# A change to a kernel

A Trainium2 kernel in raw Bass. Each change is traced through the code before it is run; then its result is given, and at the end why.

## The inputs

From the reference program:

~~~python
D_MODEL = 1024
BATCH = 1
SEQ = 512
DEPTH = 1
HEAD_DIM = 64
N_HEADS_TOTAL = D_MODEL // HEAD_DIM
A_HEADS = N_HEADS_TOTAL // 4
B_HEADS = 3 * N_HEADS_TOTAL // 8
C_HEADS = N_HEADS_TOTAL - A_HEADS - B_HEADS
C_KV_HEADS = 2
C_GROUP = C_HEADS // C_KV_HEADS
A_QK_DIM = HEAD_DIM // 2
A_V_DIM = HEAD_DIM
MOBA_BLOCK = 256
MOBA_TOPK = 3
MOBA_QCHUNK = 32
WINDOW = 128
DENSE_QBLOCK = 128
ALIBI_MAX = 8.0
A_Q_W = A_HEADS * 2 * A_QK_DIM
A_K_W = A_HEADS * 2 * A_QK_DIM
A_V_W = A_HEADS * A_V_DIM
B_W = B_HEADS * HEAD_DIM
C_Q_W = C_HEADS * HEAD_DIM
C_KV_W = C_KV_HEADS * HEAD_DIM
IN_WIDTH = A_Q_W + A_K_W + A_V_W + 3 * B_W + C_Q_W + 2 * C_KV_W
MIX_WIDTH = A_V_W + B_W + C_Q_W
PEER_HEADS = 8
PEER_NKEYS = 128
PEER_N = PEER_NKEYS * PEER_NKEYS
PEER_TOPK = 16
PEER_QDIM = 256
PEER_CHUNK = 128
N_MOD = 6
EPS = 1e-6
kernel_name = "hymba_diff_moba_swa_peer_adaln"
_drawn_inputs = setup_inputs
def setup_inputs(seed: int = 0) -> dict:
    key = jax.random.key(seed)
    ks = jax.random.split(key, 20)
    f32 = jnp.float32
    D = D_MODEL
    def nrm(k, shape, scale):
        return jax.random.normal(k, shape, f32) * scale
    return {
        "x": nrm(ks[0], (BATCH, SEQ, D), 1.0),
        "c": nrm(ks[1], (BATCH, D), 1.0),
        "norm1_g": 1.0 + nrm(ks[2], (DEPTH, D), 0.02),
        "norm2_g": 1.0 + nrm(ks[3], (DEPTH, D), 0.02),
        "w_ada": nrm(ks[4], (DEPTH, D, N_MOD * D), 0.5 * D ** -0.5),
        "b_ada": nrm(ks[5], (DEPTH, N_MOD * D), 0.02),
        "w_in": nrm(ks[6], (DEPTH, D, IN_WIDTH), D ** -0.5),
        "w_out": nrm(ks[7], (DEPTH, MIX_WIDTH, D), MIX_WIDTH ** -0.5),
        "lam_q1": nrm(ks[8], (DEPTH, A_QK_DIM), 0.1),
        "lam_k1": nrm(ks[9], (DEPTH, A_QK_DIM), 0.1),
        "lam_q2": nrm(ks[10], (DEPTH, A_QK_DIM), 0.1),
        "lam_k2": nrm(ks[11], (DEPTH, A_QK_DIM), 0.1),
        "subln_g": 1.0 + nrm(ks[12], (DEPTH, A_V_DIM), 0.02),
        "sinks": nrm(ks[13], (DEPTH, C_HEADS), 0.5),
        "peer_wq": nrm(ks[14], (DEPTH, D, PEER_HEADS * PEER_QDIM), D ** -0.5),
        "peer_keys": nrm(ks[15], (DEPTH, PEER_HEADS, 2, PEER_NKEYS, PEER_QDIM // 2), (PEER_QDIM // 2) ** -0.5),
        "peer_u": nrm(ks[16], (DEPTH, PEER_N, D), D ** -0.5),
        "peer_v": nrm(ks[17], (DEPTH, PEER_N, D), (PEER_HEADS * PEER_TOPK) ** -0.5),
        "final_g": 1.0 + nrm(ks[18], (D,), 0.02),
    }
def setup_inputs(seed=0):
    import zlib
    import numpy as np
    out = dict(_drawn_inputs(seed))
    spreads = {}
    factors = {'norm1_g': 8.0,
     'norm2_g': 8.0,
     'b_ada': 3.997,
     'lam_q1': 64.0,
     'lam_k1': 64.0,
     'lam_q2': 6.187,
     'lam_k2': 8.0,
     'subln_g': 8.0,
     'sinks': 64.0,
     'peer_wq': 3.691,
     'peer_keys': 3.719,
     'peer_u': 4.102,
     'peer_v': 3.717,
     'final_g': 8.142}
    for name, (base, spread) in spreads.items():
        noise = np.random.default_rng([zlib.crc32(name.encode()), seed]).standard_normal(out[name].shape)
        drawn = base * np.exp(spread * noise) if base else spread * noise
        out[name] = __import__('jax').numpy.asarray(drawn.astype(out[name].dtype))
    for name, factor in factors.items():
        out[name] = (out[name] * factor).astype(out[name].dtype)
    return out
~~~

## The kernel

This version passes the check below. Parts that the changes do not touch are left out, as marked.

~~~python
import numpy as np
import concourse.bass as bass
from concourse import mybir
from contextlib import ExitStack
P = 128
D, S = 1024, 512
KD = D // P
NT = S // P
HD = 64
NA, NB, NCH = 4, 6, 6
CG = NCH // 2
NHEADS = NA + NB + NCH
QK_TILES, V_COLS = 14, 768
IN_TILES = QK_TILES + V_COLS // P
PH, TOPK, NKEYS = 8, 16, 128
NCHUNK = NKEYS
GT = 1
DT = S - GT * P
GB = 32
AHEAD = 8
EPS = 1e-6
LAM_INIT = 0.8 - 0.6
MASKED = -1e30
SLOPES = [2.0 ** (-8.0 * n / NHEADS) for n in range(1, NHEADS + 1)]
def head_plan():
    plan = []
    for h in range(NA):
        maps = [(h // 2, 2 + h // 2, 64 * (h % 2) + 32 * m, 32) for m in range(2)]
        plan.append(("A", maps, 32 ** -0.5, SLOPES[NCH + h], h * HD, None))
    for h in range(NB):
        plan.append(("B", [(4 + h // 2, 7 + h // 2, 64 * (h % 2), 64)], 64 ** -0.5,
                     SLOPES[NCH + NA + h], 256 + h * HD, None))
    for h in range(NCH):
        kv = h // CG
        plan.append(("C", [(10 + h % CG, 13, 64 * kv, 64)], 64 ** -0.5, SLOPES[h], 640 + kv * HD, h))
    return plan
def peer_block_kernel(nc, x, c_col, norm1_col, w_ada, b_ada, w_in, w_out, lam_vecs, subln_row, sinks_row,
                      norm2_row, wq, keys_t, peer_u, peer_v, u_t, final_row, out):
    f32, u32, f32r = mybir.dt.float32, mybir.dt.uint32, mybir.dt.float32r
    ALU, ACT, AX = mybir.AluOpType, mybir.ActivationFunctionType, mybir.AxisListType.X
    ctx = ExitStack()
    with ctx:
        def sb(name, shape, dt=f32):
            return ctx.enter_context(nc.sbuf_tensor(name, shape, dt))
        def sem(name):
            return ctx.enter_context(nc.semaphore(name))
        base = -(-nc.sbuf_base // 32) * 32
        slab = sb("slab", [P, 184 * 256])
        def at(name, kib, shape, dt=f32):
            return nc.alloc_sbuf_tensor_at(name, shape, dt, offset=base + int(kib * 1024))
# ... lines 51 to 64 left out
        a_act = at("a_act", 20, [P, AHEAD, DT])
        y0 = at("y0", 32, [P, D])
        g_in = at("g_in", 36, [P, 2, DT // GB, 4, GB])
        cols = at("cols", 36, [P, 3, DT])
        v_raw = at("v_raw", 48, [P, 2, D])
# ... lines 70 to 76 left out
        g_out = [at("g_out0", 112, [P, P, GB]), at("g_out1", 140, [P, P, GB])]
        hot_j = at("hot_j", 128, [P, 2, 4, P])
        hot_i = at("hot_i", 132, [P, 2, 4, P])
# ... lines 80 to 102 left out
        MAPS = NA + NHEADS
# ... lines 104 to 118 left out
        iota16 = sb("iota16", [P, TOPK])
        iota_k = sb("iota_k", [P, NKEYS])
        stage = sb("stage", [P, 4], u32)
        four = sb("four", [P, 2, 4])
        dots = sb("dots", [P, 2])
        act_g = sb("act_g", [P, 2])
        wgt = sb("wgt", [P, 2])
        late = v_sb[:, :, :].rearrange("p t c -> p (t c)")
# ... lines 127 to 140 left out
        bank = {n: ctx.enter_context(nc.psum_tensor("bank_" + n, [P, 512], f32))
# ... lines 142 to 157 left out
        s_a1, s_hT, s_qk, s_v = sem("mod_cols_ready"), sem("hT_ready"), sem("qk_ready"), sem("v_ready")
# ... lines 159 to 166 left out
        s_stg, s_clear = sem("staged"), sem("slots_cleared")
        s_dot, s_dgelu, s_wgt, s_acc = sem("row_dots"), sem("row_gelus"), sem("row_weights"), sem("row_sums")
        s_hhi, s_hlo = sem("h_hi_ready"), sem("h_lo_ready")
        s_u, s_v = [sem("u_loaded0"), sem("u_loaded1")], [sem("v_loaded0"), sem("v_loaded1")]
        s_uhi, s_ulo, s_vhi, s_vlo = sem("u_hi_ready"), sem("u_lo_ready"), sem("v_hi_ready"), sem("v_lo_ready")
        s_a, s_gelu, s_pw, s_whi, s_w = sem("a_done"), sem("gelu_done"), sem("w_product"), sem("w_hi"), sem("w_ready")
        s_yv = sem("v_product_done")
        s_g = [sem("gates_loaded0"), sem("gates_loaded1")]
        s_four = sem("four_ready")
        s_j, s_i, s_gm, s_gt = sem("hot_j_ready"), sem("hot_i_ready"), sem("gates_made"), sem("gates_taken")
        s_gst = [sem("gates_stored0"), sem("gates_stored1")]
        s_x2, s_f2, s_fs, s_res = sem("x2_ready"), sem("x2_squares"), sem("x2_std"), sem("result_ready")
        gates = nc.dram_tensor("gates", [DT // GB, P, NCHUNK, GB], f32).ap()
        y_bank = [[bank["S0"], bank["S1"]], [bank["S2"], bank["T0"]], [bank["T1"], bank["G"]]]
        def after(eng, s, n):
            if isinstance(n, int) and n < 1:
                return
            eng.wait_ge(s, n)
        def within(i, last=NCHUNK - 1):
            return not isinstance(i, int) or i <= last
        def chunk_loop(eng, body, looped=(1, 14)):
            turns = NCHUNK // AHEAD
            for t in range(looped[0]):
                for c in range(AHEAD):
                    body(t * AHEAD + c, c)
            with eng.Fori(*looped) as t:
                for c in range(AHEAD):
                    body(t * AHEAD + c, c)
            for t in range(looped[1], turns):
                for c in range(AHEAD):
                    body(t * AHEAD + c, c)
        def over(i, c, n):
            return i // n if isinstance(i, int) else (i - c) // n + c // n
        def gate_blocks(eng, tile, body):
            if tile == 0:
                for b in range(4):
                    body(b, b % 2)
            else:
                with eng.Fori(2 * tile, 2 * tile + 2) as two:
                    for b in range(2):
                        body(2 * two + b, b)
        tally = {}
        def done(eng, ins, s):
            tally[s.name] = tally.get(s.name, 0) + 1
            ins.then_inc(s, 1)
            eng.wait_ge(s, tally[s.name])
        plan = head_plan()
        JOBS = [(i, j) for i in range(NT) for j in range(NHEADS)]
# ... lines 215 to 217 left out
        ADA_ORDER = [1, 0, 2, 4, 3, 5]
        ADA_HALVES = [(s, b) for s in ADA_ORDER for b in range(2)]
        N = len(JOBS)
        def key_tiles(i, j):
            return range(max(0, i - 1), i + 1) if plan[j][0] == "C" else range(i + 1)
        block = ctx.enter_context(nc.Block())
        @block.tensor
        def _(pe):
            def take(b, key):
                if fillings[b]:
                    pe.wait_ge(free[b], fillings[b])
                fillings[b] += 1
                turn[key] = (b, fillings[b])
                return bank[b]
            def emptied(key):
                b, n = turn[key]
                pe.wait_ge(free[b], n)
# ... lines 235 to 253 left out
            def mod_row(n):
                ps = take("G", ("row", n))
                pe.wait_ge(s_accd, n + 1)
                pe.matmul(ps[:, :], ones[:, :], mod_acc[:, n % 2, :], start=True, stop=False)
                pe.matmul(ps[:, :], ones[0:1, :], b_half[0:1, n % 2, :], start=False, stop=True)\
                    .then_inc(full["G"], 1)
# ... lines 260 to 286 left out
            def scores(J):
                i, j = JOBS[J]
                kt = key_tiles(i, j)
                for m, (qt, kk, part, rows) in enumerate(plan[j][1]):
                    b = f"S{maps_done[0] % 3}"
                    maps_done[0] += 1
                    ps = take(b, ("s", first_map[J] + m))
                    pe.matmul(ps[:, 0:len(kt) * P], qkT[part:part + rows, qt, i * P:i * P + P],
                              qkT[part:part + rows, kk, kt[0] * P:(kt[-1] + 1) * P],
                              start=True, stop=True).then_inc(full[b], 1)
            def transpose_probs(J):
                i, j = JOBS[J]
                b = f"T{J % 2}"
                ps = take(b, ("pT", J))
                if plan[j][0] == "A":
                    pe.wait_ge(s_comb, i * NA + j + 1)
                else:
                    pe.wait_ge(s_exp, first_map[J] + 1)
                for n, kt in enumerate(key_tiles(i, j)):
                    mm = pe.transpose(ps[:, n * P:n * P + P], Sb[:, first_map[J] % 4, n * P:n * P + P], ident[:, :])
                mm.then_inc(full[b], 1)
# ... lines 308 to 359 left out
            def key_scores(e):
                emptied(("q", e))
                for i in range(NT):
                    ps = take(kb[i], ("sc", e // 4, i)) if e % 4 == 0 else bank[kb[i]]
                    mm = pe.matmul(ps[:, (e % 4) * P:(e % 4) * P + P], qT[:, e % 3, i * P:i * P + P], keys[:, e, :],
                                   start=True, stop=True)
                    if e % 4 == 3:
                        mm.then_inc(full[kb[i]], 1)
                if e % 4 != 3:
                    mm.then_inc(s_qTu, 1)
# ... lines 370 to 381 left out
                if e >= 1:
                    key_scores(e - 1)
            key_scores(2 * PH - 1)
            def a_chunk(i, c):
                if not within(i):
                    return
                ps = bank[f"O{c % 2}"]
                after(pe, s_gelu, i - 1)
                pe.wait_ge(s_uhi, i + 1)
                pe.wait_ge(s_ulo, i + 1)
                q = c % 2
                for k in range(KD):
                    kk = slice(k * P, k * P + P)
                    pe.matmul(ps[:, 0:DT], u_hi[:, q, kk], h_hi[:, k, :], start=(k == 0), stop=False)
                    pe.matmul(ps[:, 0:DT], u_hi[:, q, kk], h_lo[:, k, :], start=False, stop=False)
                    mm = pe.matmul(ps[:, 0:DT], u_lo[:, q, kk], h_hi[:, k, :], start=False, stop=(k == KD - 1))
                mm.then_inc(s_a, 1)
            for i in range(NT):
                b, n = turn[("sc", 3, i)]
                pe.wait_ge(free[b], n)
            for k in range(KD):
                pe.wait_ge(s_hlo, k + 1)
                pe.wait_ge(s_hhi, k + 1)
            for i in range(AHEAD):
                a_chunk(i, i)
            for tile in range(NT - GT):
                ps = take("G", ("cols", tile))
                pe.wait_ge(s_idx, tile + 1)
                for n, m in enumerate((key_f[:, tile + GT, 0, :], key_f[:, tile + GT, 1, :], gate[:, tile + GT, :])):
                    mm = pe.transpose(ps[:, n * P:n * P + P], m, ident[:, :])
                mm.then_inc(full["G"], 1)
                def block_gates(tb, parity):
                    for b in range(GB // 4):
                        B = tb * (GB // 4) + b
                        ps = bank[f"T{b % 2}"]
                        after(pe, s_gt, B - 1)
                        pe.wait_ge(s_j, B + 1)
                        pe.wait_ge(s_i, B + 1)
                        for tok in range(4):
                            mm = pe.matmul(ps[:, tok * P:tok * P + P], hot_j[:, b % 2, tok, :], hot_i[:, b % 2, tok, :],
                                           start=True, stop=True)
                        mm.then_inc(s_gm, 1)
                gate_blocks(pe, tile, block_gates)
            emptied(("cols", NT - GT - 1))
            pe.wait_ge(s_gt, DT // 4)
            def v_chunk(i, c):
                pe.wait_ge(s_w, i + 1)
                pe.wait_ge(s_vlo, i + 1)
                q = c % 2
                first, last = isinstance(i, int) and i == 0, isinstance(i, int) and i == NCHUNK - 1
                for t in range(NT - GT):
                    tt = slice(t * P, t * P + P)
                    for n, (w, v) in enumerate(((w_hi, v_hi), (w_hi, v_lo), (w_lo, v_hi))):
                        for half in range(2):
                            mm = pe.matmul(y_bank[t][half][:, :], w[:, q, tt], v[:, q, half * 512:half * 512 + 512],
                                           start=(first and n == 0), stop=(last and n == 2))
                mm.then_inc(s_yv, 1)
            def both(i, c):
                v_chunk(i, c)
                a_chunk(i + AHEAD, c)
            chunk_loop(pe, both, (1, 15))
        def taken(eng, key):
            b, n = turn[key]
            eng.wait_ge(full[b], n)
            return bank[b]
        def emptied(eng, key):
            b, n = turn[key]
            eng.wait_ge(free[b], n)
        def half_used(eng, n):
            if n < 3:
                eng.wait_ge(s_modu, n + 1)
            else:
                taken(eng, "mod_cols" if n == 3 else ("row", n))
        def freeing(key):
            return free[turn[key][0]]
        def pv_done(eng, J):
            i, j = JOBS[J]
            if j % 8 == 7:
                taken(eng, ("o", i, j // 8))
            else:
                eng.wait_ge(s_pv, J + 1 - (J + 1) // 8)
        def map_bufs_free(eng, m):
            if m >= 4:
                J = max(a for a in range(N) if first_map[a] <= m - 4)
                taken(eng, ("pT", J))
        @block.sync
        def _(sp):
            def ada(n):
                s, b = ADA_HALVES[n]
                if n >= 2:
                    sp.wait_ge(s_accd, n - 1)
                    half_used(sp, n - 2)
                dst = ring_a[:, 4 * (n % 2):4 * (n % 2) + 4, :].rearrange("p a b -> p (a b)")
                at = s * D + b * 512
                sp.dma_start(dst.rearrange("p (k c) -> p k c", k=KD),
                             w_ada[:, at:at + 512].rearrange("(k p) c -> p k c", p=P)).then_inc(s_ada[n % 2], 16)
                sp.dma_start(b_half[0:1, n % 2, :], b_ada[0:1, at:at + 512]).then_inc(s_ada[n % 2], 16)
            def win(e):
                if e >= 8:
                    b, n = turn[("qk", e - 8)]
                    sp.wait_ge(full[b], n)
                sp.dma_start(ring_w[:, e % 8, :], w_in[e]).then_inc(s_win[e % 8], 16)
# ... lines 484 to 506 left out
            sp.dma_start(g1_row[:, :], final_row.partition_broadcast(P)).then_inc(s_fin, 16)
            def load_u(i, c):
                if within(i):
                    after(sp, s_ulo, i - 1)
                    sp.dma_start(u_raw[:, c % 2, :], u_t[bass.ds(i, 1)].rearrange("o p d -> p (o d)"))\
                      .then_inc(s_u[c % 2], 16)
            def load_v(i, c):
                if within(i):
                    after(sp, s_vlo, i - 1)
                    sp.dma_start(v_raw[:, c % 2, :], peer_v[bass.ds(i * P, P), :]).then_inc(s_v[c % 2], 16)
            def load_g(q, parity):
                if within(q, NCHUNK // 4 - 1):
                    after(sp, s_pw, 4 * (q - 1))
                    sp.dma_start(g_in[:, parity, :, :, :].rearrange("p b i t -> p b (i t)"),
                                 gates[:, :, bass.ds(4 * q, 4), :].rearrange("b p i t -> p b (i t)"))\
                      .then_inc(s_g[parity], 16)
            for e in (13, 14, 15):
                b, n = turn[("q", e)]
                sp.wait_ge(full[b], n)
            for i in range(AHEAD + 2):
                load_u(i, i)
            for tile in range(NT - GT):
                def store_gates(tb, parity):
                    sp.wait_ge(s_gt, (tb + 1) * (GB // 4))
                    sp.dma_start(gates[bass.ds(tb, 1)].rearrange("o p i t -> p (o i t)"),
                                 g_out[parity][:, :, :].rearrange("p i t -> p (i t)")).then_inc(s_gst[parity], 16)
                gate_blocks(sp, tile, store_gates)
            for parity in range(2):
                sp.wait_ge(s_gst[parity], 16 * (DT // GB // 2))
            sp.wait_ge(s_idx, NT)
            for q in range(2):
                load_g(q, q)
                load_v(q, q)
            def loads(i, c):
                load_v(i + 2, c)
                load_u(i + AHEAD + 2, c)
                if c % 4 == 3:
                    load_g(over(i, c, 4) + 2, c // 4)
            chunk_loop(sp, loads)
            for i in range(NT):
                sp.wait_ge(s_res, i + 1)
# ... lines 548 to 550 left out
        def _(pool):
# ... lines 552 to 567 left out
            for k in range(KD):
                emptied(pool, ("h2T", k))
                pool.wait_ge(s_hhi, k + 1)
                pool.tensor_tensor(h_lo[:, k, :], hT[:, k, GT * P:S], h_hi[:, k, :].bitcast(f32), ALU.subtract)\
                    .then_inc(s_hlo, 1)
            def split_u(i, c):
                if not within(i):
                    return
                pool.wait_ge(s_uhi, i + 1)
                pool.tensor_tensor(u_lo[:, c % 2, :], u_raw[:, c % 2, :], u_hi[:, c % 2, :].bitcast(f32),
                                   ALU.subtract).then_inc(s_ulo, 1)
            for i in range(AHEAD):
                split_u(i, i)
            for tile in range(NT - GT):
                emptied(pool, ("cols", tile))
                def hot_second(tb, parity):
                    for b in range(GB // 4):
                        B = tb * (GB // 4) + b
                        after(pool, s_gm, B - 1)
                        pool.sem_inc(s_clear, 1)
                        pool.tensor_copy(four[:, b % 2, :], cols[:, 1, bass.ds(tb * GB + 4 * b, 4)]).then_inc(s_four, 1)
                        pool.wait_ge(s_four, B + 1)
                        pool.sem_inc(s_clear, 1)
                        for tok in range(4):
                            ins = pool.tensor_scalar(hot_j[:, b % 2, tok, :], iota_k[:, :],
                                                     four[:, b % 2, tok:tok + 1], None, ALU.is_equal)
                        ins.then_inc(s_j, 1)
                gate_blocks(pool, tile, hot_second)
            def gather(n, c):
                if not within(n):
                    return
                if not isinstance(n, int) or n >= 4:
                    pool.wait_ge(s_dot, n - 3)
                    pool.sem_inc(s_clear, 1)
                    pool.wait_ge(s_acc, n - 3)
                    pool.sem_inc(s_clear, 1)
                pool.tensor_copy(stage[:, c % 4:c % 4 + 1], eidx[:, bass.ds(n, 1)]).then_inc(s_stg, 1)
                pool.wait_ge(s_stg, n + 1)
                pool.sem_inc(s_clear, 1)
                for table, slot in ((peer_u, 2 * (c % 4)), (peer_v, 2 * (c % 4) + 1)):
                    pool.indirect_dma_start(rows[slot][:, :], None, table[:, :],
                                            bass.IndirectOffsetOnAxis(stage[:, c % 4:c % 4 + 1], 0))\
                        .then_inc(s_got[slot], 16)
            pool.wait_ge(s_idx, NT)
            for parity in range(2):
                pool.wait_ge(s_gst[parity], 16 * (DT // GB // 2))
            gather(0, 0)
            gather(1, 1)
            def split_and_gather(i, c):
                split_u(i + AHEAD, c)
                gather(i + 2, c + 2)
            chunk_loop(pool, split_and_gather)
        @block.scalar
        def _(act):
# ... lines 622 to 657 left out
            def take_pT(J):
                n = len(key_tiles(*JOBS[J])) * P
                ps = taken(act, ("pT", J))
                if J >= 2:
                    pv_done(act, J - 2)
                act.activation(pT[:, J % 2, 0:n], ps[:, 0:n], ACT.Copy).then_inc(freeing(("pT", J)), 1)
# ... lines 664 to 688 left out
            def take_scores(g):
                for i in range(NT):
                    ps = taken(act, ("sc", g, i))
                    n = g * NT + i
                    if n >= 8:
                        act.wait_ge(s_scu, n - 7)
                    act.activation(sc[:, n % 8, :], ps[:, :], ACT.Copy).then_inc(freeing(("sc", g, i)), 1)
# ... lines 696 to 707 left out
            def u_high(i, c):
                if not within(i):
                    return
                after(act, s_a, i - 1)
                act.wait_ge(s_u[c % 2], 16 * (over(i, c, 2) + 1))
                act.activation(u_hi[:, c % 2, :], u_raw[:, c % 2, :], ACT.Copy).then_inc(s_uhi, 1)
            def v_high(i, c):
                if not within(i):
                    return
                after(act, s_yv, i - 1)
                act.wait_ge(s_v[c % 2], 16 * (over(i, c, 2) + 1))
                act.activation(v_hi[:, c % 2, :], v_raw[:, c % 2, :], ACT.Copy).then_inc(s_vhi, 1)
            def gelu(i, c):
                if not within(i):
                    return
                after(act, s_pw, i - AHEAD + 1)
                act.wait_ge(s_a, i + 1)
                act.activation(a_act[:, c % AHEAD, :], bank[f"O{c % 2}"][:, 0:DT], ACT.Gelu).then_inc(s_gelu, 1)
            u_high(0, 0)
            for i in range(AHEAD):
                u_high(i + 1, i + 1)
                gelu(i, i)
            for tile in range(NT - GT):
                act.wait_ge(s_gd, tile + 1)
                act.activation(gate[:, tile + GT, :], gate[:, tile + GT, :], ACT.Exp).then_inc(s_ge, 1)
                def take_gates(tb, parity):
                    for b in range(GB // 4):
                        B = tb * (GB // 4) + b
                        if b == 0:
                            after(act, s_gst[parity], 16 * over(tb, parity, 2))
                        act.wait_ge(s_gm, B + 1)
                        act.activation(g_out[parity][:, :, 4 * b:4 * b + 4].rearrange("p i t -> p t i"),
                                       bank[f"T{b % 2}"][:, :].rearrange("p (t i) -> p t i", t=4), ACT.Copy)\
                           .then_inc(s_gt, 1)
                gate_blocks(act, tile, take_gates)
            for tile in range(GT):
                act.wait_ge(s_gd, NT)
                act.activation(gate[:, tile, :], gate[:, tile, :], ACT.Exp).then_inc(s_ge, 1)
            for parity in range(2):
                act.wait_ge(s_gst[parity], 16 * (DT // GB // 2))
            v_high(0, 0)
            def parts(i, c):
                v_high(i + 1, c + 1)
                u_high(i + AHEAD + 1, c + 1)
                gelu(i + AHEAD, c)
                act.wait_ge(s_dot, i + 1)
                after(act, s_wgt, i - 1)
                act.activation(act_g[:, c % 2:c % 2 + 1], dots[:, c % 2:c % 2 + 1], ACT.Gelu).then_inc(s_dgelu, 1)
            chunk_loop(act, parts)
            act.wait_ge(s_f2, 1)
            act.activation(rstd[:, 2 * NT:3 * NT], ss[:, 2 * NT:3 * NT], ACT.Sqrt).then_inc(s_fs, 1)
        @block.vector
        def _(dve):
            def bcast(ap, shape):
                return ap.to_broadcast(shape)
# ... lines 763 to 796 left out
            def mod_row(n):
                ps = taken(dve, ("row", n))
                dst = {2: g1_row, 4: a2_row, 3: sh2_row, 5: g2_row}[ADA_HALVES[n][0]]
                at = slice(512 * ADA_HALVES[n][1], 512 * ADA_HALVES[n][1] + 512)
                if ADA_HALVES[n][0] == 4:
                    ins = dve.scalar_tensor_tensor(out=dst[:, at], in0=ps[:, :], scalar=1.0, in1=dst[:, at],
                                                   op0=ALU.add, op1=ALU.mult)
                else:
                    ins = dve.tensor_copy(dst[:, at], ps[:, :])
                ins.then_inc(freeing(("row", n)), 1)
# ... lines 807 to 884 left out
            def add_mixer(i):
                for half in range(2):
                    at = slice(512 * half, 512 * half + 512)
                    ps = taken(dve, ("y", i, half))
                    dve.tensor_tensor(mod_acc[:, half, :], ps[:, :], g1_row[:, at], ALU.mult)\
                       .then_inc(freeing(("y", i, half)), 1)
                    emptied(dve, ("y", i, half))
                    ins = dve.tensor_tensor(x_sb[:, i, at], x_sb[:, i, at], mod_acc[:, half, :], ALU.add)
                    done(dve, ins, s_x1 if half else s_dv)
# ... lines 894 to 961 left out
            HK = PH * TOPK
            def decode(i):
                pos = topp[:, i, :, :].rearrange("p h k -> p (h k)")
                done(dve, dve.tensor_scalar(side_u[:, 0, :], pos, 4, None, ALU.logical_shift_right), s_dv)
                done(dve, dve.tensor_scalar(side_u[:, 1, :], pos, 15, None, ALU.bitwise_and), s_dv)
                done(dve, dve.tensor_copy(side_f[:, :, :], side_u[:, :, :]), s_dv)
                done(dve, dve.tensor_copy(sif[:, :, :, :], si[:, i, :, :, :]), s_dv)
                for s in range(2):
                    hot = onehot.rearrange("p (a b) -> p a b", b=TOPK)
                    done(dve, dve.tensor_tensor(hot, iota16[:, :].unsqueeze(1).to_broadcast([P, HK, TOPK]),
                                                side_f[:, s, :].unsqueeze(2).to_broadcast([P, HK, TOPK]),
                                                ALU.is_equal), s_dv)
                    for h in range(PH):
                        hot = onehot.rearrange("p (h k a) -> p h k a", k=TOPK, a=TOPK)[:, h, :, :]
                        ins = dve.tensor_tensor(hot, hot, sif[:, h, s, :].unsqueeze(1).to_broadcast([P, TOPK, TOPK]),
                                                ALU.mult)
                        tally[s_dv.name] += 1
                        ins.then_inc(s_dv, 1)
                    dve.wait_ge(s_dv, tally[s_dv.name])
                    done(dve, dve.tensor_reduce(key_f[:, i, s, :], onehot.rearrange("p (a b) -> p a b", b=TOPK),
                                                AX, ALU.add), s_dv)
                if i < GT:
                    done(dve, dve.scalar_tensor_tensor(out=eidx[:, :], in0=key_f[:, i, 0, :], scalar=float(NKEYS),
                                                       in1=key_f[:, i, 1, :], op0=ALU.mult, op1=ALU.add), s_dv)
                gt = gate[:, i, :].rearrange("p (h k) -> p h k", k=TOPK)
                done(dve, dve.tensor_tensor(gt, topv[:, i, :, :], topv[:, i, :, 0:1].to_broadcast([P, PH, TOPK]),
                                            ALU.subtract), s_gd)
                dve.wait_ge(s_ge, tally[s_gd.name])
                done(dve, dve.tensor_reduce(gsum[:, :], gt, AX, ALU.add), s_dv)
                done(dve, dve.reciprocal(gsum[:, :], gsum[:, :]), s_dv)
                done(dve, dve.tensor_tensor(gt, gt, gsum[:, :].unsqueeze(2).to_broadcast([P, PH, TOPK]),
                                            ALU.mult), s_idx)
# ... lines 994 to 996 left out
            for tile in range(NT - GT):
                decode(tile + GT)
                ps = taken(dve, ("cols", tile))
                dve.tensor_copy(cols[:, :, tile * P:tile * P + P], ps[:, 0:3 * P].rearrange("p (a b) -> p a b", b=P))\
                   .then_inc(freeing(("cols", tile)), 1)
                emptied(dve, ("cols", tile))
                def hot_first(tb, parity):
                    for b in range(GB // 4):
                        B = tb * (GB // 4) + b
                        after(dve, s_gm, B - 1)
                        for tok in range(4):
                            n = tb * GB + 4 * b + tok
                            ins = dve.tensor_scalar(hot_i[:, b % 2, tok, :], iota_k[:, :], cols[:, 0, bass.ds(n, 1)],
                                                    cols[:, 2, bass.ds(n, 1)], ALU.is_equal, ALU.mult)
                        ins.then_inc(s_i, 1)
                gate_blocks(dve, tile, hot_first)
            for tile in range(GT):
                decode(tile)
            done(dve, dve.memset(y0[:, :], 0.0), s_dv)
            dve.wait_ge(s_gm, DT // 4)
            for parity in range(2):
                dve.wait_ge(s_gst[parity], 16 * (DT // GB // 2))
            def weigh(i, c):
                dve.wait_ge(s_g[(c // 4) % 2], 16 * (over(i, c, 8) + 1))
                dve.wait_ge(s_gelu, i + 1)
                dve.tensor_tensor(w_f[:, :].rearrange("p (b t) -> p b t", t=GB),
                                  a_act[:, c, :].rearrange("p (b t) -> p b t", t=GB),
                                  g_in[:, (c // 4) % 2, :, c % 4, :], ALU.mult).then_inc(s_pw, 1)
                dve.wait_ge(s_pw, i + 1)
                after(dve, s_yv, i - 1)
                dve.tensor_copy(w_hi[:, c % 2, :], w_f[:, :]).then_inc(s_whi, 1)
                dve.wait_ge(s_whi, i + 1)
                dve.tensor_tensor(w_lo[:, c % 2, :], w_f[:, :], w_hi[:, c % 2, :].bitcast(f32), ALU.subtract)\
                   .then_inc(s_w, 1)
                dve.wait_ge(s_w, i + 1)
            def row_sum(n, c):
                q = slice(c % 2, c % 2 + 1)
                dve.wait_ge(s_dgelu, n + 1)
                dve.tensor_tensor(wgt[:, q], act_g[:, q], gate[:, 0, bass.ds(n, 1)], ALU.mult).then_inc(s_wgt, 1)
                dve.wait_ge(s_wgt, n + 1)
                after(dve, s_acc, n)
                dve.wait_ge(s_got[2 * (c % 4) + 1], 16 * (over(n, c, 4) + 1))
                dve.scalar_tensor_tensor(out=y0[:, :], in0=rows[2 * (c % 4) + 1][:, :], scalar=wgt[:, q], in1=y0[:, :],
                                         op0=ALU.mult, op1=ALU.add).then_inc(s_acc, 1)
            def chunk(i, c):
                weigh(i, c)
                dve.wait_ge(s_vhi, i + 1)
                dve.tensor_tensor(v_lo[:, c % 2, :], v_raw[:, c % 2, :], v_hi[:, c % 2, :].bitcast(f32), ALU.subtract)\
                   .then_inc(s_vlo, 1)
                after(dve, s_dot, i)
                dve.wait_ge(s_got[2 * (c % 4)], 16 * (over(i, c, 4) + 1))
                dve.scalar_tensor_tensor(out=junk[:, :], in0=rows[2 * (c % 4)][:, :], scalar=1.0, in1=h2[:, 0, :],
                                         op0=ALU.mult, op1=ALU.mult, accum_out=dots[:, c % 2:c % 2 + 1])\
                   .then_inc(s_dot, 1)
                if not isinstance(i, int) or i:
                    row_sum(i - 1, c - 1 if c else AHEAD - 1)
# ... lines 1053 to 1076 left out
def kernel(**inputs):
# ... lines 1078 to 1098 left out
    for name, v in data.items():
        v = np.ascontiguousarray(v)
        arrays["in_" + name] = v
        args.append(nc.dram_tensor("in_" + name, v.shape, mybir.dt.from_np(v.dtype), kind="ExternalInput").ap())
    args.append(nc.dram_tensor("out_0", (1, S, D), mybir.dt.float32, kind="ExternalOutput").ap())
# ... lines 1104 to 1106 left out
~~~

## The check

Each version is built for the chip and then run in the instruction-level simulator with its race detector on. The run must end, and the outputs must be finite and agree with the reference within bounds. A version can fail by a data race, a semaphore race, a deadlock, NaN or inf, wrong values, a read of memory that it has not written, or a refusal by the build. The simulator fills memory that was never written with NaN and refuses most reads of bytes that still belong to an earlier tile. The race detector takes semaphore waits and drains, with what follows from them, as order. Queue order serves between TensorE's matmuls and transposes, except in the row-tile case below; on another engine it does not order a compute instruction's write after an earlier compute instruction's read, whatever the distance. It also counts as data races, when nothing orders them, two engines on one PSUM bank and 32-partition quadrant, reads included; two matmuls from different row tiles of one tiling mode into one bank and quadrant; and two Pool instructions in which different Q7 cores both read or both write the same 16 partitions, the cores being counted from each operand's start partition. A wait on an engine's compute instruction covers its earlier compute instructions. Most reads of SBUF or PSUM bytes last written under another tensor's name are refused, padding included.

## Change 1, to the kernel above

~~~diff
--- before.py
+++ after.py
@@ -18,6 +18,9 @@
 DT = S - GT * P
 GB = 32
 AHEAD = 8
+SPILL = 40
+EARLY = SPILL + AHEAD
+MAIN = NCHUNK - SPILL
 EPS = 1e-6
 LAM_INIT = 0.8 - 0.6
 MASKED = -1e30
@@ -119,7 +122,6 @@
         iota16 = sb("iota16", [P, TOPK])
         iota_k = sb("iota_k", [P, NKEYS])
         stage = sb("stage", [P, 4], u32)
-        four = sb("four", [P, 2, 4])
         dots = sb("dots", [P, 2])
         act_g = sb("act_g", [P, 2])
         wgt = sb("wgt", [P, 2])
@@ -172,11 +174,12 @@
         s_a, s_gelu, s_pw, s_whi, s_w = sem("a_done"), sem("gelu_done"), sem("w_product"), sem("w_hi"), sem("w_ready")
         s_yv = sem("v_product_done")
         s_g = [sem("gates_loaded0"), sem("gates_loaded1")]
-        s_four = sem("four_ready")
-        s_j, s_i, s_gm, s_gt = sem("hot_j_ready"), sem("hot_i_ready"), sem("gates_made"), sem("gates_taken")
+        s_j, s_gm, s_gt = sem("hot_rows_ready"), sem("gates_made"), sem("gates_taken")
+        s_as, s_al = sem("gelus_stored"), [sem("gelus_loaded0"), sem("gelus_loaded1")]
         s_gst = [sem("gates_stored0"), sem("gates_stored1")]
         s_x2, s_f2, s_fs, s_res = sem("x2_ready"), sem("x2_squares"), sem("x2_std"), sem("result_ready")
         gates = nc.dram_tensor("gates", [DT // GB, P, NCHUNK, GB], f32).ap()
+        spill = nc.dram_tensor("spill", [SPILL // 4, P, 4, DT], f32).ap()
         y_bank = [[bank["S0"], bank["S1"]], [bank["S2"], bank["T0"]], [bank["T1"], bank["G"]]]
         def after(eng, s, n):
             if isinstance(n, int) and n < 1:
@@ -184,27 +187,31 @@
             eng.wait_ge(s, n)
         def within(i, last=NCHUNK - 1):
             return not isinstance(i, int) or i <= last
-        def chunk_loop(eng, body, looped=(1, 14)):
-            turns = NCHUNK // AHEAD
-            for t in range(looped[0]):
-                for c in range(AHEAD):
-                    body(t * AHEAD + c, c)
-            with eng.Fori(*looped) as t:
-                for c in range(AHEAD):
-                    body(t * AHEAD + c, c)
-            for t in range(looped[1], turns):
-                for c in range(AHEAD):
-                    body(t * AHEAD + c, c)
+        def chunk_loop(eng, body, turns=((0, 1), (1, 9), (9, 10), (10, 11), (11, 15), (15, 16))):
+            for first, end in turns:
+                late = first * AHEAD >= MAIN
+                if end - first == 1:
+                    for c in range(AHEAD):
+                        body(first * AHEAD + c, c, late)
+                else:
+                    with eng.Fori(first, end) as t:
+                        for c in range(AHEAD):
+                            body(t * AHEAD + c, c, late)
+        def chunk_of(m, late):
+            if isinstance(m, int):
+                late = m >= MAIN
+            return m - MAIN if late else m + SPILL
         def over(i, c, n):
             return i // n if isinstance(i, int) else (i - c) // n + c // n
         def gate_blocks(eng, tile, body):
             if tile == 0:
                 for b in range(4):
-                    body(b, b % 2)
+                    body(b, b % 2, 16 + 2 * b)
             else:
                 with eng.Fori(2 * tile, 2 * tile + 2) as two:
                     for b in range(2):
-                        body(2 * two + b, b)
+                        body(2 * two + b, b, 4 * two + (16 + 4 * tile + 2 * b))
+        BEFORE = [range(0, 16), range(24, 28), range(36, 40)]
         tally = {}
         def done(eng, ins, s):
             tally[s.name] = tally.get(s.name, 0) + 1
@@ -382,45 +389,47 @@
                 if e >= 1:
                     key_scores(e - 1)
             key_scores(2 * PH - 1)
-            def a_chunk(i, c):
+            def a_chunk(i, c, part=range(KD)):
                 if not within(i):
                     return
                 ps = bank[f"O{c % 2}"]
-                after(pe, s_gelu, i - 1)
-                pe.wait_ge(s_uhi, i + 1)
-                pe.wait_ge(s_ulo, i + 1)
+                if part[0] == 0:
+                    after(pe, s_gelu, i - 1)
+                    pe.wait_ge(s_uhi, i + 1)
+                    pe.wait_ge(s_ulo, i + 1)
                 q = c % 2
-                for k in range(KD):
+                for k in part:
                     kk = slice(k * P, k * P + P)
                     pe.matmul(ps[:, 0:DT], u_hi[:, q, kk], h_hi[:, k, :], start=(k == 0), stop=False)
                     pe.matmul(ps[:, 0:DT], u_hi[:, q, kk], h_lo[:, k, :], start=False, stop=False)
                     mm = pe.matmul(ps[:, 0:DT], u_lo[:, q, kk], h_hi[:, k, :], start=False, stop=(k == KD - 1))
-                mm.then_inc(s_a, 1)
+                if part[-1] == KD - 1:
+                    mm.then_inc(s_a, 1)
             for i in range(NT):
                 b, n = turn[("sc", 3, i)]
                 pe.wait_ge(free[b], n)
             for k in range(KD):
                 pe.wait_ge(s_hlo, k + 1)
                 pe.wait_ge(s_hhi, k + 1)
-            for i in range(AHEAD):
-                a_chunk(i, i)
             for tile in range(NT - GT):
+                for i in BEFORE[tile]:
+                    a_chunk(i, i)
                 ps = take("G", ("cols", tile))
                 pe.wait_ge(s_idx, tile + 1)
                 for n, m in enumerate((key_f[:, tile + GT, 0, :], key_f[:, tile + GT, 1, :], gate[:, tile + GT, :])):
                     mm = pe.transpose(ps[:, n * P:n * P + P], m, ident[:, :])
                 mm.then_inc(full["G"], 1)
-                def block_gates(tb, parity):
+                def block_gates(tb, parity, i):
                     for b in range(GB // 4):
                         B = tb * (GB // 4) + b
                         ps = bank[f"T{b % 2}"]
                         after(pe, s_gt, B - 1)
                         pe.wait_ge(s_j, B + 1)
-                        pe.wait_ge(s_i, B + 1)
                         for tok in range(4):
                             mm = pe.matmul(ps[:, tok * P:tok * P + P], hot_j[:, b % 2, tok, :], hot_i[:, b % 2, tok, :],
                                            start=True, stop=True)
                         mm.then_inc(s_gm, 1)
+                        a_chunk(i + b // 4, 2 * parity + b // 4, range(2 * (b % 4), 2 * (b % 4) + 2))
                 gate_blocks(pe, tile, block_gates)
             emptied(("cols", NT - GT - 1))
             pe.wait_ge(s_gt, DT // 4)
@@ -436,10 +445,11 @@
                             mm = pe.matmul(y_bank[t][half][:, :], w[:, q, tt], v[:, q, half * 512:half * 512 + 512],
                                            start=(first and n == 0), stop=(last and n == 2))
                 mm.then_inc(s_yv, 1)
-            def both(i, c):
-                v_chunk(i, c)
-                a_chunk(i + AHEAD, c)
-            chunk_loop(pe, both, (1, 15))
+            def both(m, c, late):
+                v_chunk(m, c)
+                if not late and not (isinstance(m, int) and m + EARLY >= NCHUNK):
+                    a_chunk(m + EARLY, c)
+            chunk_loop(pe, both, ((0, 1), (1, 10), (10, 11), (11, 15), (15, 16)))
         def taken(eng, key):
             b, n = turn[key]
             eng.wait_ge(full[b], n)
@@ -510,38 +520,41 @@
                     after(sp, s_ulo, i - 1)
                     sp.dma_start(u_raw[:, c % 2, :], u_t[bass.ds(i, 1)].rearrange("o p d -> p (o d)"))\
                       .then_inc(s_u[c % 2], 16)
-            def load_v(i, c):
-                if within(i):
-                    after(sp, s_vlo, i - 1)
-                    sp.dma_start(v_raw[:, c % 2, :], peer_v[bass.ds(i * P, P), :]).then_inc(s_v[c % 2], 16)
-            def load_g(q, parity):
+            def load_v(m, c, late):
+                if within(m):
+                    after(sp, s_vlo, m - 1)
+                    sp.dma_start(v_raw[:, c % 2, :], peer_v[bass.ds(chunk_of(m, late) * P, P), :])\
+                      .then_inc(s_v[c % 2], 16)
+            def load_g(q, parity, late):
                 if within(q, NCHUNK // 4 - 1):
                     after(sp, s_pw, 4 * (q - 1))
                     sp.dma_start(g_in[:, parity, :, :, :].rearrange("p b i t -> p b (i t)"),
-                                 gates[:, :, bass.ds(4 * q, 4), :].rearrange("b p i t -> p b (i t)"))\
+                                 gates[:, :, bass.ds(chunk_of(4 * q, late), 4), :].rearrange("b p i t -> p b (i t)"))\
                       .then_inc(s_g[parity], 16)
+                    if late or (isinstance(q, int) and 4 * q >= MAIN):
+                        sp.dma_start(a_act[:, 4 * parity:4 * parity + 4, :].rearrange("p i t -> p (i t)"),
+                                     spill[bass.ds(q - MAIN // 4, 1)].rearrange("o p i t -> p (o i t)"))\
+                          .then_inc(s_al[parity], 16)
             for e in (13, 14, 15):
                 b, n = turn[("q", e)]
                 sp.wait_ge(full[b], n)
-            for i in range(AHEAD + 2):
-                load_u(i, i)
-            for tile in range(NT - GT):
-                def store_gates(tb, parity):
-                    sp.wait_ge(s_gt, (tb + 1) * (GB // 4))
-                    sp.dma_start(gates[bass.ds(tb, 1)].rearrange("o p i t -> p (o i t)"),
-                                 g_out[parity][:, :, :].rearrange("p i t -> p (i t)")).then_inc(s_gst[parity], 16)
-                gate_blocks(sp, tile, store_gates)
+            load_u(0, 0)
+            load_u(1, 1)
+            with sp.Fori(1, EARLY // 2 + 1) as two:
+                load_u(2 * two, 0)
+                load_u(2 * two + 1, 1)
             for parity in range(2):
                 sp.wait_ge(s_gst[parity], 16 * (DT // GB // 2))
             sp.wait_ge(s_idx, NT)
             for q in range(2):
-                load_g(q, q)
-                load_v(q, q)
-            def loads(i, c):
-                load_v(i + 2, c)
-                load_u(i + AHEAD + 2, c)
+                load_g(q, q, False)
+                load_v(q, q, False)
+            def loads(m, c, late):
+                load_v(m + 2, c, late)
+                if not late:
+                    load_u(m + EARLY + 2, c)
                 if c % 4 == 3:
-                    load_g(over(i, c, 4) + 2, c // 4)
+                    load_g(over(m, c, 4) + 2, c // 4, late)
             chunk_loop(sp, loads)
             for i in range(NT):
                 sp.wait_ge(s_res, i + 1)
@@ -576,23 +589,9 @@
                 pool.wait_ge(s_uhi, i + 1)
                 pool.tensor_tensor(u_lo[:, c % 2, :], u_raw[:, c % 2, :], u_hi[:, c % 2, :].bitcast(f32),
                                    ALU.subtract).then_inc(s_ulo, 1)
-            for i in range(AHEAD):
-                split_u(i, i)
-            for tile in range(NT - GT):
-                emptied(pool, ("cols", tile))
-                def hot_second(tb, parity):
-                    for b in range(GB // 4):
-                        B = tb * (GB // 4) + b
-                        after(pool, s_gm, B - 1)
-                        pool.sem_inc(s_clear, 1)
-                        pool.tensor_copy(four[:, b % 2, :], cols[:, 1, bass.ds(tb * GB + 4 * b, 4)]).then_inc(s_four, 1)
-                        pool.wait_ge(s_four, B + 1)
-                        pool.sem_inc(s_clear, 1)
-                        for tok in range(4):
-                            ins = pool.tensor_scalar(hot_j[:, b % 2, tok, :], iota_k[:, :],
-                                                     four[:, b % 2, tok:tok + 1], None, ALU.is_equal)
-                        ins.then_inc(s_j, 1)
-                gate_blocks(pool, tile, hot_second)
+            with pool.Fori(0, EARLY // 2) as two:
+                split_u(2 * two, 0)
+                split_u(2 * two + 1, 1)
             def gather(n, c):
                 if not within(n):
                     return
@@ -613,9 +612,10 @@
                 pool.wait_ge(s_gst[parity], 16 * (DT // GB // 2))
             gather(0, 0)
             gather(1, 1)
-            def split_and_gather(i, c):
-                split_u(i + AHEAD, c)
-                gather(i + 2, c + 2)
+            def split_and_gather(m, c, late):
+                if not late:
+                    split_u(m + EARLY, c)
+                gather(m + 2, c + 2)
             chunk_loop(pool, split_and_gather)
         @block.scalar
         def _(act):
@@ -717,20 +717,31 @@
                 after(act, s_yv, i - 1)
                 act.wait_ge(s_v[c % 2], 16 * (over(i, c, 2) + 1))
                 act.activation(v_hi[:, c % 2, :], v_raw[:, c % 2, :], ACT.Copy).then_inc(s_vhi, 1)
-            def gelu(i, c):
+            def gelu(i, slot, c, n4):
                 if not within(i):
                     return
-                after(act, s_pw, i - AHEAD + 1)
                 act.wait_ge(s_a, i + 1)
-                act.activation(a_act[:, c % AHEAD, :], bank[f"O{c % 2}"][:, 0:DT], ACT.Gelu).then_inc(s_gelu, 1)
+                act.activation(a_act[:, slot, :], bank[f"O{c % 2}"][:, 0:DT], ACT.Gelu).then_inc(s_gelu, 1)
+            def early(i, c, half, n4):
+                u_high(i + 1, c + 1)
+                if c == 0:
+                    after(act, s_as, 16 * (n4 - 1))
+                gelu(i, bass.ds(4 * half + c, 1), c, n4)
+                if c == 3 and not (isinstance(i, int) and i >= SPILL):
+                    store(half, n4)
+            def store(half, n4):
+                act.wait_ge(s_gelu, 4 * n4 + 4)
+                act.dma_start(spill[bass.ds(n4, 1)].rearrange("o p i t -> p (o i t)"),
+                              a_act[:, bass.ds(4 * half, 4), :].rearrange("p i t -> p (i t)")).then_inc(s_as, 16)
             u_high(0, 0)
-            for i in range(AHEAD):
-                u_high(i + 1, i + 1)
-                gelu(i, i)
             for tile in range(NT - GT):
+                for i in BEFORE[tile]:
+                    early(i, i % 4, (i // 4) % 2, i // 4)
                 act.wait_ge(s_gd, tile + 1)
                 act.activation(gate[:, tile + GT, :], gate[:, tile + GT, :], ACT.Exp).then_inc(s_ge, 1)
-                def take_gates(tb, parity):
+                def take_gates(tb, parity, i):
+                    n4 = (i - 2 * parity) // 4
+                    half = n4 % 2 if isinstance(n4, int) else (n4 * -1 + 8 if tile == 1 else n4 + -10)
                     for b in range(GB // 4):
                         B = tb * (GB // 4) + b
                         if b == 0:
@@ -739,6 +750,17 @@
                         act.activation(g_out[parity][:, :, 4 * b:4 * b + 4].rearrange("p i t -> p t i"),
                                        bank[f"T{b % 2}"][:, :].rearrange("p (t i) -> p t i", t=4), ACT.Copy)\
                            .then_inc(s_gt, 1)
+                        if b % 4 == 3:
+                            c = 2 * parity + b // 4
+                            u_high(i + b // 4 + 1, c + 1)
+                            if c == 0:
+                                after(act, s_as, 16 * (n4 - 1))
+                            gelu(i + b // 4, bass.ds(4 * half + c, 1), c, n4)
+                            if c == 3 and tile < 2:
+                                store(half, n4)
+                    act.wait_ge(s_gt, (tb + 1) * (GB // 4))
+                    act.dma_start(gates[bass.ds(tb, 1)].rearrange("o p i t -> p (o i t)"),
+                                  g_out[parity][:, :, :].rearrange("p i t -> p (i t)")).then_inc(s_gst[parity], 16)
                 gate_blocks(act, tile, take_gates)
             for tile in range(GT):
                 act.wait_ge(s_gd, NT)
@@ -746,12 +768,15 @@
             for parity in range(2):
                 act.wait_ge(s_gst[parity], 16 * (DT // GB // 2))
             v_high(0, 0)
-            def parts(i, c):
-                v_high(i + 1, c + 1)
-                u_high(i + AHEAD + 1, c + 1)
-                gelu(i + AHEAD, c)
-                act.wait_ge(s_dot, i + 1)
-                after(act, s_wgt, i - 1)
+            def parts(m, c, late):
+                v_high(m + 1, c + 1)
+                if not late:
+                    u_high(m + EARLY + 1, c + 1)
+                    if within(m + EARLY):
+                        act.wait_ge(s_pw, m + 1)
+                    gelu(m + EARLY, c, c, None)
+                act.wait_ge(s_dot, m + 1)
+                after(act, s_wgt, m - 1)
                 act.activation(act_g[:, c % 2:c % 2 + 1], dots[:, c % 2:c % 2 + 1], ACT.Gelu).then_inc(s_dgelu, 1)
             chunk_loop(act, parts)
             act.wait_ge(s_f2, 1)
@@ -1000,25 +1025,30 @@
                 dve.tensor_copy(cols[:, :, tile * P:tile * P + P], ps[:, 0:3 * P].rearrange("p (a b) -> p a b", b=P))\
                    .then_inc(freeing(("cols", tile)), 1)
                 emptied(dve, ("cols", tile))
-                def hot_first(tb, parity):
+                def hot_rows(tb, parity, i):
                     for b in range(GB // 4):
                         B = tb * (GB // 4) + b
                         after(dve, s_gm, B - 1)
                         for tok in range(4):
                             n = tb * GB + 4 * b + tok
-                            ins = dve.tensor_scalar(hot_i[:, b % 2, tok, :], iota_k[:, :], cols[:, 0, bass.ds(n, 1)],
-                                                    cols[:, 2, bass.ds(n, 1)], ALU.is_equal, ALU.mult)
-                        ins.then_inc(s_i, 1)
-                gate_blocks(dve, tile, hot_first)
+                            dve.tensor_scalar(hot_i[:, b % 2, tok, :], iota_k[:, :], cols[:, 0, bass.ds(n, 1)],
+                                              cols[:, 2, bass.ds(n, 1)], ALU.is_equal, ALU.mult)
+                            ins = dve.tensor_scalar(hot_j[:, b % 2, tok, :], iota_k[:, :], cols[:, 1, bass.ds(n, 1)],
+                                                    None, ALU.is_equal)
+                        ins.then_inc(s_j, 1)
+                gate_blocks(dve, tile, hot_rows)
             for tile in range(GT):
                 decode(tile)
             done(dve, dve.memset(y0[:, :], 0.0), s_dv)
             dve.wait_ge(s_gm, DT // 4)
             for parity in range(2):
                 dve.wait_ge(s_gst[parity], 16 * (DT // GB // 2))
-            def weigh(i, c):
+            def weigh(i, c, late):
                 dve.wait_ge(s_g[(c // 4) % 2], 16 * (over(i, c, 8) + 1))
-                dve.wait_ge(s_gelu, i + 1)
+                if late:
+                    dve.wait_ge(s_al[c // 4], 16 * (over(i, c, 8) - MAIN // 8 + 1))
+                else:
+                    dve.wait_ge(s_gelu, i + SPILL + 1)
                 dve.tensor_tensor(w_f[:, :].rearrange("p (b t) -> p b t", t=GB),
                                   a_act[:, c, :].rearrange("p (b t) -> p b t", t=GB),
                                   g_in[:, (c // 4) % 2, :, c % 4, :], ALU.mult).then_inc(s_pw, 1)
@@ -1038,8 +1068,8 @@
                 dve.wait_ge(s_got[2 * (c % 4) + 1], 16 * (over(n, c, 4) + 1))
                 dve.scalar_tensor_tensor(out=y0[:, :], in0=rows[2 * (c % 4) + 1][:, :], scalar=wgt[:, q], in1=y0[:, :],
                                          op0=ALU.mult, op1=ALU.add).then_inc(s_acc, 1)
-            def chunk(i, c):
-                weigh(i, c)
+            def chunk(i, c, late):
+                weigh(i, c, late)
                 dve.wait_ge(s_vhi, i + 1)
                 dve.tensor_tensor(v_lo[:, c % 2, :], v_raw[:, c % 2, :], v_hi[:, c % 2, :].bitcast(f32), ALU.subtract)\
                    .then_inc(s_vlo, 1)
~~~

### Trace

1. The diff, hunk by hunk.
- Constants: `SPILL` 40, `EARLY` 48, `MAIN` 88.
- `four`, `s_four` and `s_i` go. `s_as`, `s_al[2]` and the DRAM tensor `spill` [10, P, 4, 384] come.
- `chunk_loop` gets turns and a `late` flag, `chunk_of` maps m to a chunk, `gate_blocks` passes a chunk index, and `BEFORE` lists unrolled chunks.
- PE: `a_chunk` takes a part of k and runs inside `block_gates` (banks O0/O1 beside T0/T1).
- SP: `load_u` goes into a `Fori`, `load_v` and `load_g` are remapped, `spill` is read into `a_act`, and the gate stores leave SP.
- Pool: the one-hot work goes, and `split_u` loops over 48 chunks.
- ACT: `early` and `store` are new, and the gate stores move here.
- DVE: `hot_rows` writes `hot_i` and `hot_j`; `weigh` waits on `s_al` when late.

2. Turns. m = 0..87 maps to chunks 40..127 and m = 88..127 to chunks 0..39. Turn 0 is unrolled, 1..8 looped, 9 and 10 unrolled, 11..14 looped late, 15 unrolled late. The largest looped early m is 71: `load_u(m + EARLY + 2)` reaches 121, and turn 9 stops at 127 through `within`. PE loops t = 1..9, so m + 48 reaches exactly 127. At turn 10, `load_v(88)` and `load_v(89)` have integer m, and `chunk_of` gives 0 and 1. All in bounds.

3. u stream. SP loads 0, 1, then 2..49 through `Fori(1, 25)`; Pool splits 0..47. `load_u(2)` waits `s_ulo >= 1`, so u_raw slot 0 is free. At m = 0 the chain continues with load 50, split 48 and `u_high(49)`. ACT's u_high(48) comes from chunk 47: `u_high(i + b // 4 + 1, c + 1)`. No gap or repeat appears.

4. Gate blocks, chunk numbers. Tile 0: b = 0..3 give i = 16, 18, 20, 22, and two chunks a block make 16..23. `BEFORE[1]` covers 24..27. Tile 1: two = 2 gives 28 and 30, two = 3 gives 32 and 34. `BEFORE[2]` covers 36..39. Tile 2 gives 40..47. `half`: n4 = 7 gives 1, 8 gives 0 (`n4 * -1 + 8`); n4 = 10 gives 0, 11 gives 1. These are the right slots of `a_act`.

5. Does the interleaving deadlock? In a block, PE finishes chunk i at b = 3. ACT takes b = 0..3, issues `u_high(i+1)` (needs `s_a >= i`, already met), then `gelu(i)` needs `s_a >= i + 1`. PE reaches that after b = 3, which needs only `s_gt >= B - 1` from b = 0, 1 and DVE's `s_j >= B + 1`. PE at b = 4 waits `s_gelu >= i`, `s_uhi >= i + 2` and `s_ulo >= i + 2`; the first two are issued by ACT before it waits on b = 4, and SP and Pool depend only on the u chain. No cycle.

6. PSUM. A partial chunk stays open in O0 or O1 while gate matmuls fill T0/T1. The PSUM page of the Trainium skill makes a clearing region one bank by the quadrants written, so the T matmuls do not clear O's bits. ACT reads O only after `s_a`, when PE has moved to the other O bank.

7. One-hots. `hot_rows` waits `s_gm >= B - 1`, so slot b % 2 of both buffers is no longer read by PE. DVE increments `s_j` on the last `hot_j` write; a wait on an engine's compute instruction covers its earlier compute instructions, so `hot_i` is covered without `s_i`. The `cols` copy is awaited by `emptied(dve, ("cols", tile))`. Fp32 scalars from SBUF are legal on DVE.

8. Gate stores on ACT. Before the DMA, ACT waits `s_gt >= (tb + 1) * 8`, its own copies. Each reuse waits `s_gst[parity]` at 16 times the earlier stores of that parity. At most one store per parity semaphore is in flight at a wait, so its count has one meaning.

9. Gelu stores. The lines are `act.dma_start(spill[bass.ds(n4, 1)]...).then_inc(s_as, 16)` and, at c == 0 of group n4, `after(act, s_as, 16 * (n4 - 1))`. One semaphore serves both halves. By hand in `BEFORE[0]`:
- n4 = 0: no wait; chunks 0..3 fill slots 0..3; `store(0, 0)` waits `s_gelu >= 4` and is issued.
- n4 = 1: the wait value is 0 and is skipped; slots 4..7 fill; `store(1, 1)` waits `s_gelu >= 8` and is issued. Nothing between them waits on store 0.
- n4 = 2: ACT waits `s_as >= 16`, with stores 0 and 1 both issued.
The total possible at that wait is 32. Must the first 16 be store 0's?

10. ACT's only waits between the two issues are on `s_u`, `s_a` and `s_gelu`. None follows from store 0's completion: `load_u`, `split_u` and `a_chunk` do not read `s_as`. Sharing ACT's queue does not help: the Trainium skill's page "DMA: Bandwidth & Descriptors" says completion is not FIFO per issuing engine and that two DMAs in flight on one semaphore can let a wait pass by mixed increments, and calls for one semaphore per in-flight slot. So `s_as >= 16` can be met by increments of store 1, while `gelu(8)` overwrites slot 0, still being read by store 0.

11. Does it recur? At n4 = 3 the wait is 32 with stores 0, 1, 2 issued; at n4 = 10 it is 144 with ten issued. At n4 = 11 it is 160, the full count, which is unambiguous. Every wait from n4 = 2 to 10 has the flaw. The other pairs, `s_al[parity]` and `s_gst[parity]`, are split by half.

12. Spill reads. Load q = 22 at m = 83 waits `s_pw >= 84`. DVE got there after `s_gelu >= 124`, which ACT reached after `s_as >= 160`. So all ten stores precede the read, and slots 0..3 have been used by weigh(80..83). q runs 22..31, `spill` index 0..9.

13. Late waits. Turn 11 asks `s_al >= 16`, turn 15 asks 80; each parity has five loads. Next load q waits `s_pw >= 4 * (q - 1)`, after the previous same-parity load was consumed, so that count is sound. Looped early reuse: `act.wait_ge(s_pw, m + 1)` frees slot c before chunk m + 48 overwrites it.

14. Weighing. The remapping, chunk order, PSUM and late loads hold. The fault is the single `s_as`: its wait for 16 at n4 = 2 can be met by either of two unordered stores, in unrolled code early in the gate phase, on every build. The same flaw leaves the overwrite of `a_act` unordered, but the ambiguous semaphore wait comes first. The forecast is a semaphore race; a pass remains possible only if the detector treats DMAs of one queue as completing in order.

Verdict before the run: it fails with a semaphore race (chance of passing: 14 in 100).

### Result

The version failed with a semaphore race.

~~~text
SemaphoreRace: Activation (I-6581) waits for semaphore $219 gelus_stored >= 16, which can be met by Activation (I-6554) (incremented it to 16) and also by Activation (I-6576) (incremented it to 32): on hardware the wait may pass after either.
~~~

## Why change 1 failed

Another version passed the same check. Against the failing version:

~~~diff
--- before.py
+++ after.py
@@ -724,12 +724,11 @@
                 act.activation(a_act[:, slot, :], bank[f"O{c % 2}"][:, 0:DT], ACT.Gelu).then_inc(s_gelu, 1)
             def early(i, c, half, n4):
                 u_high(i + 1, c + 1)
-                if c == 0:
-                    after(act, s_as, 16 * (n4 - 1))
                 gelu(i, bass.ds(4 * half + c, 1), c, n4)
                 if c == 3 and not (isinstance(i, int) and i >= SPILL):
                     store(half, n4)
             def store(half, n4):
+                after(act, s_as, 16 * n4)
                 act.wait_ge(s_gelu, 4 * n4 + 4)
                 act.dma_start(spill[bass.ds(n4, 1)].rearrange("o p i t -> p (o i t)"),
                               a_act[:, bass.ds(4 * half, 4), :].rearrange("p i t -> p (i t)")).then_inc(s_as, 16)
@@ -753,14 +752,14 @@
                         if b % 4 == 3:
                             c = 2 * parity + b // 4
                             u_high(i + b // 4 + 1, c + 1)
-                            if c == 0:
-                                after(act, s_as, 16 * (n4 - 1))
                             gelu(i + b // 4, bass.ds(4 * half + c, 1), c, n4)
                             if c == 3 and tile < 2:
                                 store(half, n4)
                     act.wait_ge(s_gt, (tb + 1) * (GB // 4))
                     act.dma_start(gates[bass.ds(tb, 1)].rearrange("o p i t -> p (o i t)"),
                                   g_out[parity][:, :, :].rearrange("p i t -> p (i t)")).then_inc(s_gst[parity], 16)
+                if tile == 2:
+                    act.wait_ge(s_as, 16 * (SPILL // 4))
                 gate_blocks(act, tile, take_gates)
             for tile in range(GT):
                 act.wait_ge(s_gd, NT)
@@ -1046,7 +1045,7 @@
             def weigh(i, c, late):
                 dve.wait_ge(s_g[(c // 4) % 2], 16 * (over(i, c, 8) + 1))
                 if late:
-                    dve.wait_ge(s_al[c // 4], 16 * (over(i, c, 8) - MAIN // 8 + 1))
+                    dve.wait_ge(s_al[c // 4], 2 * (i - c) - 2 * MAIN + 16)
                 else:
                     dve.wait_ge(s_gelu, i + SPILL + 1)
                 dve.tensor_tensor(w_f[:, :].rearrange("p (b t) -> p b t", t=GB),
~~~

The fault is the single semaphore `s_as` carrying two gelu stores in flight. `store(half, n4)` issued a DMA ending in `.then_inc(s_as, 16)` without waiting for the previous store. The only check came at c == 0 of a group: `after(act, s_as, 16 * (n4 - 1))`. For n4 = 0 and 1 that wait is skipped, so both stores were issued. At n4 = 2 ACT waits for 16 while 32 is possible. The message reports exactly this: `gelus_stored >= 16` can be met by I-6554 (to 16) or I-6576 (to 32). These are stores 0 and 1: only `store` increments `s_as`, and ACT issues the stores in order.

The repair's `after(act, s_as, 16 * n4)` inside `store` holds each store until all earlier ones have landed. At the c == 0 gelu of group n4, store n4 - 2 is then already proven complete, so removing the old waits is safe. `act.wait_ge(s_as, 16 * (SPILL // 4))` before tile 2's gate blocks covers the last store before chunk 40 onward reuses slots and before `spill` is read. This is a cure.

The DMA page supplies the rule: completion is not FIFO per issuing engine, and two DMAs sharing a semaphore can pass a wait with mixed increments. A chip could therefore let `gelu(8)` overwrite a slot that store 0 still reads (not run).

The trace in hindsight. The forecast was right; steps 9 and 10 decided it: wait of 16, two stores issued, nothing ordering their completions. Step 11's range recounts correctly: n4 = 2 to 10 wait 16 to 144 with one extra store out, and n4 = 11 waits 160, the full count. Step 12 recounts: load q = 22 waits `s_pw >= 84`. Step 13's values 16 and 80 are right for turns 11 and 15. The result settles step 14's doubt about whether the checker takes one queue's DMAs as completing in order: it does not. The late `s_al` wait was rewritten too, but 2 * (i - c) - 2 * 88 + 16 gives the same 16 and 80, so it changes no count; the message says nothing of it.

To carry over. When a change adds DMAs that share one semaphore, count at each wait how many have been issued; if more have been issued than the waited value counts, and the increments of the extra ones are not ordered after those counted, the wait does not identify which ones landed.
